# A change to a kernel

A Trainium2 kernel in Tile for eight cores. Each change is traced through the code before it is run; then its result is given, and at the end why.

## The inputs

From the reference program:

~~~python
D_MODEL = 1024
BATCH = 1
SEQ = 256
DEPTH = 2
N_MIXERS = 2
ALPHA = (2 * DEPTH) ** 0.25
BETA = (8 * DEPTH) ** -0.25
LN_EPS = 1e-5
D_FF = 2816
GM_WIDTH = 3 * D_MODEL
GM_CHUNK = 128
GM_GROUPS = 16
GM_GCH = GM_WIDTH // GM_GROUPS
HEAD_DIM = 64
N_HEADS = D_MODEL // HEAD_DIM
N_KV = 4
HPG = N_HEADS // N_KV
CMP_BLOCK = 32
CMP_STRIDE = 16
CMP_HIDDEN = 256
SLC_BLOCK = 64
SLC_TOP = 16
WINDOW = 512
Q_BLOCK = 128
ROPE_THETA = 10000.0
NEG = -1e30
NSA_COLS = N_HEADS * HEAD_DIM + 6 * N_KV * HEAD_DIM + 3 * N_HEADS
kernel_name = 'hybrid_gmlp_nsa_macaron_deepnorm'
_first_inputs = setup_float32
_narrow_inputs = setup_float32
_drawn_inputs = setup_float32
def setup_float32(seed: int = 0) -> dict:
    key = jax.random.key(0)
    kx, k0, k1 = jax.random.split(key, 3)
    out = {'x': jax.random.normal(kx, (BATCH, SEQ, D_MODEL), jnp.float32)}
    out.update(_layer(k0, 'l0_', 0))
    out.update(_layer(k1, 'l1_', 1))
    return out
def setup_float32(seed=0):
    import zlib
    import numpy as np
    out = dict(_first_inputs(seed))
    spreads = {}
    factors = {'l0_ln1_g': 5.372,
     'l0_ln1_b': 5.1,
     'l0_gm_ln_g': 8.0,
     'l0_gm_ln_b': 8.0,
     'l0_ln2_g': 5.856,
     'l0_ln2_b': 5.371,
     'l0_ln3_g': 5.567,
     'l0_ln3_b': 5.403,
     'l1_ln1_g': 5.599,
     'l1_ln1_b': 5.219,
     'l1_nsa_cmp_pe_k': 8.0,
     'l1_nsa_cmp_w1_k': 2.751,
     'l1_nsa_cmp_pe_v': 19.074,
     'l1_ln2_g': 28.674,
     'l1_ln2_b': 27.176,
     'l1_ln3_g': 31.964,
     'l1_ln3_b': 30.361}
    for name, (base, spread) in spreads.items():
        noise = np.random.default_rng([zlib.crc32(name.encode()), seed]).standard_normal(out[name].shape)
        drawn = base * np.exp(spread * noise) if base else spread * noise
        out[name] = __import__('jax').numpy.asarray(drawn.astype(out[name].dtype))
    for name, factor in factors.items():
        out[name] = (out[name] * factor).astype(out[name].dtype)
    return out
def setup_float32(seed=0):
    out = dict(_narrow_inputs(seed))
    wider = {'l1_ln2_g': 4.68, 'l1_ln2_b': 4.68, 'l1_ln3_g': 6.34, 'l1_ln3_b': 6.35}
    for name, times in wider.items():
        mean = out[name].mean()
        out[name] = (mean + times * (out[name] - mean)).astype(out[name].dtype)
    return out
def setup_float32(seed=0):
    import zlib
    import numpy as np
    out = dict(_drawn_inputs(seed))
    spreads = {}
    factors = {}
    for name, (base, spread) in spreads.items():
        noise = np.random.default_rng([zlib.crc32(name.encode()), seed]).standard_normal(out[name].shape)
        drawn = base * np.exp(spread * noise) if base else spread * noise
        out[name] = __import__('jax').numpy.asarray(drawn.astype(out[name].dtype))
    for name, factor in factors.items():
        out[name] = (out[name] * factor).astype(out[name].dtype)
    return out
def setup_inputs():
    return {k: jnp.asarray(v).astype(jnp.bfloat16) for k, v in setup_float32(0).items()}
~~~

## The kernel

This version passes the check below.

~~~python
import math
import ml_dtypes
import numpy as np
import concourse.bass as bass
from concourse import mybir
BF = mybir.dt.bfloat16
FH = mybir.dt.float16
F32 = mybir.dt.float32
ACT = mybir.ActivationFunctionType
ALU = mybir.AluOpType
AX = mybir.AxisListType
ENG = mybir.EngineType
GROUPS = [list(range(8))]
ALPHA = 4.0 ** 0.25
EPS = 1e-5
NSUB = 6
GMW = 3072
CORES = ("core_a", "core_b", "hbm")
def input_shard_spec():
    spec = {}
    for l in (0, 1):
        for f in (1, 2):
            spec[f"l{l}_ffn{f}_w_out"] = (CORES, None)
    spec["l0_gm_ln_g"] = (CORES,)
    spec["l0_gm_ln_b"] = (CORES,)
    spec["l0_gm_w_s"] = (CORES, None, None)
    spec["l0_gm_b_s"] = (CORES, None)
    spec["l0_gm_w_out"] = (CORES, None)
    spec["l1_nsa_w_out"] = (CORES, None)
    return spec
def _consts():
    p = np.arange(128)
    n = np.arange(16)
    eye = np.eye(128, dtype=np.float32)
    causal = np.where(p[None, :] <= p[:, None], 0.0, -1e30).astype(np.float32)
    tril = (p[None, :] <= p[:, None]).astype(np.float32)
    cm = []
    for x in (0, 1):
        ok = ((16 * n + 31)[None, :] <= (128 * x + p)[:, None]) & (n < 15)[None, :]
        cm.append(np.where(ok, 0.0, -1e30).astype(np.float32))
    ce = np.concatenate([eye, 0.5 * eye, 0.25 * eye], axis=1)
    cb = np.concatenate([causal, causal.T, cm[0], cm[1]], axis=1)
    ct = np.zeros((128, 256 + 512 + 32), np.float32)
    ct[0:16, 0:128], ct[0:16, 128:256] = cm[0].T, cm[1].T
    for q in range(4):
        ct[q, 256 + 128 * q:384 + 128 * q] = 1.0
    for q in range(2):
        ct[4 + q, 768 + 16 * q:784 + 16 * q] = 1.0
    bm = ((p[:, None] % 16) == (p[None, :] % 16)).astype(np.float32) / 1024.0
    cs = np.concatenate([bm, np.full((128, 1), -0.5)], axis=1)
    ep = np.zeros((3, 130), np.float32)
    ep[:, 0:128] = 1.0
    left = np.float32(EPS)
    for q in range(3):
        hi = np.float32(ml_dtypes.bfloat16(left))
        ep[q, 129] = hi
        left = np.float32(left - hi)
    freq = (10000.0 ** (-np.arange(32, dtype=np.float32) / np.float32(32))).astype(np.float32)
    cols = []
    for x in (0, 1):
        ang = (128 * x + p).astype(np.float32)[:, None] * freq[None, :]
        c, s = np.cos(ang), np.sin(ang)
        cols += [c, c, -s, s]
    angc = (16 * n + 31).astype(np.float32)[None, :] * freq[p % 32][:, None]
    cols += [np.cos(angc), np.sin(angc)]
    cols.append((p >= 31).astype(np.float32)[:, None])
    cf = np.concatenate(cols, axis=1).astype(np.float32)
    bf = ml_dtypes.bfloat16
    return dict(ce=ce.astype(bf), cb=cb.astype(bf), ct=ct.astype(bf), ep=ep.astype(bf), tr=tril.astype(bf),
                cs=cs.astype(np.float32), cf=cf)
ONCE = {"ra", "rb", "hx", "hq", "gsq", "gz", "wgt", "rr", "k1", "k2"}
ONCE |= {t + x for x in "01" for t in ("part", "gv", "gu", "rt", "qT", "sig", "nm", "nmr", "pT", "pTc", "oT")}
NSA_ORDER = "LALALALAAAhLAAAAAAAABABBBBABAhBAAABgBABBBAA" + "MBBBBLMBBMgBBMBMhNBhBBMCCC" + "CCCNCCCNCCNCCN"
NEED = {0: 0, 1: 3, 2: 11, 3: 17, 4: 26, 5: 35}
PACE = {("R", 0, 0): 4.2, ("G", 0, 0): 1.4, ("R", 0, 1): 2.8, ("S", 1, 0): 3.9, ("G", 0, 1): 1.4, ("R", 1, 0): 1.6, ("G", 1, 0): 1.2, ("S", 1, 1): 4.0,
        ("R", 1, 1): 3.9, ("R", 2, 0): 4.6, ("R", 2, 1): 4.9, ("R", 3, 0): 4.8, ("R", 3, 1): 1.0, ("G", 3, 1): 9}
FFN_AT = {-1: 1, 3: 1, 6: 1, 10: 1, 12: 1}
AT = {0: {0: 1, 1: 1, 4: 1, 8: 1, 10: 1}, 1: {-1: 1, 1: 1, 4: 1, 5: 1, 7: 1, 8: 1}, 2: FFN_AT, 3: FFN_AT, 5: {-1: 1, 13: 1}, (2, 0): {-1: 1, 5: 1, 8: 1, 10: 1, 12: 1}}
class Kern:
    def __init__(self, tc, ins, outs):
        self.tc, self.nc, self.ins, self.out = tc, tc.nc, ins, outs[0]
    def mm(self, out, lhsT, rhs, start, stop):
        return self.nc.tensor.matmul(out, lhsT, rhs, start=start, stop=stop)
    def ps(self, shape, dt=F32, tag="mm"):
        return self.psum[tag].tile(shape, dt, name=tag, tag=tag)
    def wk(self, shape, dt, tag):
        pool = self.work1 if tag in ONCE else self.work
        return pool.tile(shape, dt, name=tag, tag=tag)
    def load(self, out, in_):
        d = self.nc.sync.dma_start(out=out, in_=in_)
        if self.gate is not None:
            info = mybir.DependencyInfo(mybir.DependencyClass.Sync, mybir.DependencyReason.DATA)
            self.tc.add_manual_dep(d.ins, self.gate.ins.name, info, reason="paced load")
    def release(self, budget, gate, upto=0):
        self.gate = gate
        while self.loads and (budget >= self.loads[0][0] - 0.5 or self.nload - len(self.loads) < upto):
            cost, go = self.loads.pop(0)
            go()
            budget -= cost
        self.gate = None
    def ffn_chunks(self, l, f):
        ins, pid = self.ins, self.pid
        src = ins[f"l{l}_ffn{f}_w_in"].rearrange("(a p) f -> p a f", p=128)
        s2 = ins[f"l{l}_ffn{f}_w_out"]
        def win(a, q):
            def go():
                if (a, q) == (0, 0):
                    self.w[f"ffn{l}{f}"] = (self.fw.tile([128, 8, 2, 352], BF, name="wi", tag="wi"),
                                            self.fw.tile([128, 3, 1024], BF, name="wo", tag="wo"))
                wi = self.w[f"ffn{l}{f}"][0]
                self.load(wi[:, a:a + 4, q, :], src[:, a:a + 4, bass.ds(pid * 352 + 2816 * q, 352)])
            return go
        def wo01():
            self.load(self.w[f"ffn{l}{f}"][1][:, 0:2, :], s2[0:256, :].rearrange("(a p) f -> p a f", p=128))
        def wo2():
            self.load(self.w[f"ffn{l}{f}"][1][0:96, 2, :], s2[256:352, :])
        return [(1.1, win(0, 0)), (1.1, win(0, 1)), (1.1, win(4, 0)), (1.1, win(4, 1)), (1.6, wo01), (0.6, wo2)]
    def gm_chunks(self):
        ins, pp, pid = self.ins, self.pers, self.pid
        wv = pp.tile([128, 8, 384], BF, name="gwv")
        wu = pp.tile([128, 8, 384], BF, name="gwu")
        wgo = pp.tile([96, 4, 1024], BF, name="gwo")
        ws = pp.tile([128, 2, 128], BF, name="gws")
        gG = pp.tile([128, 384], BF, name="gG")
        gB = pp.tile([128, 384], BF, name="gB")
        bsr = pp.tile([128, 2, 128], BF, name="bsr")
        self.nc.gpsimd.memset(bsr[:], 0.0)
        src = ins["l0_gm_w_in"].rearrange("(a p) f -> p a f", p=128)
        self.w["gm"] = (wv, wu, wgo, ws, gG, gB, bsr)
        self.small_gm = [
            lambda: (self.load(self.kt["tr"][:], self.kd["tr"][:, :]),
                     self.load(bsr[0:1, :, :], ins["l0_gm_b_s"][:, :].unsqueeze(0))),
            lambda: (self.load(ws[:], ins["l0_gm_w_s"].rearrange("g t s -> t g s")),
                     self.load(gG[:], ins["l0_gm_ln_g"][:].partition_broadcast(128))),
            lambda: None,
            lambda: None,
            lambda: self.load(gB[:], ins["l0_gm_ln_b"][:].partition_broadcast(128))]
        def win(w, a, off):
            return lambda: self.load(w[:, a:a + 4, :], src[:, a:a + 4, bass.ds(pid * 384 + off, 384)])
        return [(1.2, win(wv, 0, 3072)), (1.2, win(wv, 4, 3072)), (1.2, win(wu, 0, 0)), (1.2, win(wu, 4, 0)), (2.4, lambda: self.load(wgo[:], ins["l0_gm_w_out"].rearrange("(a p) f -> p a f", p=96)))]
    def nsa_chunks(self):
        ins, pp, pid = self.ins, self.pers, self.pid
        wn = pp.tile([128, 8, 648], BF, name="wn")
        src = ins["l1_nsa_w_in"].rearrange("(a p) f -> p a f", p=128)
        grp = pid // 2
        w1 = pp.tile([128, 2, 16, 256], BF, name="w1")
        w2 = pp.tile([128, 2, 2, 64], BF, name="w2")
        pe = pp.tile([16, 2, 128], BF, name="pe")
        wno = pp.tile([128, 1024], BF, name="wno")
        self.w["nsa"] = (wn, w1, w2, pe, wno)
        def q():
            self.load(wn[:, :, 0:128], src[:, :, bass.ds(pid * 128, 128)])
            self.load(wn[:, :, 384:390], src[:, :, bass.ds(pid * 6 + 2560, 6)])
        def kv(j, c0):
            return lambda: self.load(wn[:, :, c0:c0 + 64], src[:, :, bass.ds(grp * 64 + 1024 + 256 * j, 64)])
        self.small_nsa = []
        for k, c in enumerate("kv"):
            self.small_nsa += [
                lambda k=k, c=c: self.load(pe[:, k, :], ins[f"l1_nsa_cmp_pe_{c}"].rearrange("(j l) d -> j (l d)", l=2)),
                lambda k=k, c=c: self.load(w2[:, k], ins[f"l1_nsa_cmp_w2_{c}"].rearrange("(b p) d -> p b d", p=128))]
        for c in ("cb", "ct", "cf"):
            self.small_nsa.append(lambda c=c: self.load(self.kt[c][:], self.kd[c][:, :]))
        def cw(k, h):
            s1 = ins[f"l1_nsa_cmp_w1_{'kv'[k]}"].rearrange("(j l) d h -> (l d) j h", l=2)
            return lambda: self.load(w1[:, k, h:h + 8, :], s1[:, h:h + 8, :])
        kvs = [(0.75, kv(j, c0)) for j, c0 in ((0, 392), (1, 520), (2, 128), (4, 192), (3, 256), (5, 320))]
        return [(1.6, cw(0, 0)), (1.6, cw(0, 8))] + kvs[:2] + [(1.9, q)] + kvs[2:] + [(1.6, cw(1, 0)), (1.6, cw(1, 8))] + \
            [(0.8, lambda: self.load(wno[:], ins["l1_nsa_w_out"][:, :]))]
    def lnp_load(self, i, w):
        src = self.ins[f"l{i // 3}_ln{i % 3 + 1}_{w}"].rearrange("(g c) -> g c", c=128)
        self.load(self.lnp[:, 2 * i + "gb".index(w), :], src.unsqueeze(1).broadcast_to([8, 16, 128]))
    def setup(self):
        nc, ins, pp = self.nc, self.ins, self.pers
        self.gate = None
        self.w = {}
        kc = _consts()
        kd = {k: nc.inline_tensor(v, name="k" + k) for k, v in kc.items()}
        self.kd = kd
        kt = {k: pp.tile(list(v.shape), F32 if v.dtype == np.float32 else BF, name="t" + k) for k, v in kc.items()}
        self.kt = kt
        ce, cs, self.cb, self.cf = kt["ce"], kt["cs"], kt["cb"], kt["cf"]
        self.lnp = pp.tile([128, 12, 128], BF, name="lnp")
        xt = pp.tile([128, 2, 1024], BF, name="xt")
        xres = pp.tile([128, 2, 128], BF, name="xres")
        x = ins["x"]
        nc.sync.dma_start(out=xt[:, 0, :], in_=x[0, 0:128, :])
        self.pid = nc.sync.partition_id()
        nc.scalar.dma_start(out=ce[:], in_=kd['ce'][:, :])
        nc.scalar.preload_act_table(ACT.Silu)
        f01 = self.ffn_chunks(0, 1)
        for _, go in f01:
            go()
        nc.sync.dma_start(out=xt[:, 1, :], in_=x[0, 128:256, :])
        for X in (0, 1):
            nc.sync.dma_start(
                out=xres[:, X, :],
                in_=x[0][bass.ds(self.pid * 16 + 128 * X, 16), :].rearrange("t (g c) -> g t c", c=128))
        nc.sync.dma_start(out=cs[:], in_=kd['cs'][:, :])
        nc.sync.dma_start(out=kt['ep'][:], in_=kd['ep'][:, :])
        for w in "gb":
            self.lnp_load(0, w)
        bigs = self.gm_chunks()
        for l, f in ((0, 2), (1, 1)):
            bigs += self.ffn_chunks(l, f)
        bigs += self.nsa_chunks() + self.ffn_chunks(1, 2)
        small = list(self.small_gm)
        for q in range(1, NSUB):
            small += [lambda q=q, w=w: self.lnp_load(q, w) for w in "gb"]
            if q == 2:
                small += self.small_nsa
        self.loads = []
        for c, go in bigs:
            pair = [go] + small[:1]
            small = small[1:]
            self.loads.append((c + 0.2 * (len(pair) - 1), lambda pair=pair: [f() for f in pair]))
        self.nload = len(self.loads)
        self.ident = ce[:, 0:128]
        self.halfI = ce[:, 128:256]
        self.quartI = ce[:, 256:384]
        self.identh = pp.tile([128, 128], FH, name="identh")
        self.causal = self.cb[:, 0:128]
        self.causalT = self.cb[:, 128:256]
        self.cmask = [self.cb[:, 256 + 16 * X:272 + 16 * X] for X in (0, 1)]
        ct = kt["ct"]
        self.cmaskT = [ct[0:16, 128 * X:128 * X + 128] for X in (0, 1)]
        self.rowsel = [ct[:, 256 + 128 * q:384 + 128 * q] for q in range(4)]
        self.rowselc = [ct[:, 768 + 16 * q:784 + 16 * q] for q in range(2)]
        self.tril = kt["tr"][:]
        self.bm = cs[:, 0:128]
        self.mhalf = cs[:, 128:129]
        self.ep1 = kt["ep"][:, 0:128]
        self.epsc = kt["ep"][:, 128:130]
        cf = self.cf
        self.cos = [cf[:, 128 * X:128 * X + 64] for X in (0, 1)]
        self.sin = [cf[:, 128 * X + 64:128 * X + 128] for X in (0, 1)]
        self.cosc = cf[:, 256:272]
        self.sinc = cf[:, 272:288]
        self.anym = cf[:, 288:289]
        def zt(shape, name, dt=BF, val=0.0):
            t = pp.tile(shape, dt, name=name)
            nc.gpsimd.memset(t[:], val)
            return t
        if NSUB > 4:
            self.KC2 = pp.tile([128, 2, 256], BF, name="KC2")
            self.hk = zt([128, 2, 16], "hk", FH)
            self.hv = zt([128, 2, 16], "hv", FH)
            self.Kc = zt([128, 2, 16], "Kc", FH)
            self.VC = zt([16, 65], "VC", BF, 1.0)
            self.nmr = [zt([128, 128], f"nmr{X}") for X in (0, 1)]
            self.KS = zt([128, 2, 2, 256], "KS", FH)
            self.VS = zt([128, 2, 2, 65], "VS", BF, 1.0)
        for t in self.gst:
            nc.gpsimd.memset(t[:, 8, 0:1], 0.0)
            nc.gpsimd.memset(t[:, 8, 1:2], EPS * GMW * GMW)
        warm = pp.tile([128, 512], BF, name="warm")
        nc.vector.memset(warm[:], 0.0)
        self.warm = warm
        self.heat(10)
        nc.vector.tensor_copy(self.identh[:], self.ident)
        self.xt, self.xres = xt, xres
        self.x0T = pp.tile([128, 2, 8, 128], BF, name="x0T")
        self.res = [None, None]
    def heat(self, n):
        wp = self.ps([128, 512])
        for _ in range(n):
            self.mm(wp[:], self.warm[:, 0:128], self.warm[:], True, True)
    def xT0(self, X):
        nc = self.nc
        for h in range(2):
            tp = self.ps([128, 4, 128], BF, "s")
            for g in range(4):
                nc.tensor.transpose(tp[:, g, :], self.xt[:, X, (4 * h + g) * 128:(4 * h + g + 1) * 128], self.ident)
            if h == 0:
                nc.vector.tensor_copy(self.x0T[:, X, 0:4, :], tp[:])
            else:
                nc.scalar.copy(self.x0T[:, X, 4:8, :], tp[:])
    def split_residual(self, xf, X, parts="hl"):
        nc = self.nc
        if "h" in parts:
            hi = self.wk([128, 128], BF, f"rhi{X}")
            lo = self.wk([128, 128], BF, f"rlo{X}")
            nc.scalar.mul(hi[:], xf, ALPHA)
            self.res[X] = (hi, lo)
        if "l" in parts:
            hi, lo = self.res[X]
            nc.vector.scalar_tensor_tensor(lo[:], xf, ALPHA, hi[:], ALU.mult, ALU.subtract)
    def xs(self, i, X, g):
        if i == 0:
            return self.x0T[:, X, g, :]
        a = self.ag[i - 1][X][:, g // 4]
        q = g % 4
        if i in (1, 4):
            return a.rearrange("p r (t g) -> p (r t) g", g=4)[:, :, q]
        return a[:, :, q * 16:(q + 1) * 16]
    def bcast(self, pairs, **kw):
        sem = self.sems[self.nsem]
        self.nsem += 1
        n = sum(self.cc.remote_dma_broadcast_einops(d, s, remote_sem=sem, **kw) for d, s in pairs)
        self.cc.wait_inc(sem, n, acquire=[d for d, _ in pairs])
    def rsdt(self, i):
        return FH if i < 5 else BF
    def rsv(self, i, X):
        ap = self.rs[i][X][:]
        return ap if i < 5 else ap.bitcast(BF)
    def out_proj(self, i, X, terms):
        nc = self.nc
        part = self.wk([128, 1024], self.rsdt(i), f"part{X}")
        o = [self.ps([128, 256]) for _ in range(4)]
        nt = len(terms)
        first = nt - 1 if nt == 3 else nt // 2
        e = 2
        order = [(n, k) for n in range(e) for k in range(first)] + [(n, k) for n in range(e) for k in range(first, nt)]
        order += [(n, k) for n in range(e, 4) for k in range(nt)]
        sem = self.sems[self.nsem]
        self.nsem += 1
        inc = 0
        rs = self.rsv(i, X)
        for q, (n, k) in enumerate(order):
            l, r = terms[k]
            self.mm(o[n][:], l, r[:, n * 256:(n + 1) * 256], k == 0, k == nt - 1)
            if k == nt - 1:
                c = n * 256
                if n % 2 or (n and (i, X) == (4, 0)):
                    g = nc.scalar.copy(part[:, c:c + 256], o[n][:])
                else:
                    nc.vector.tensor_copy(part[:, c:c + 256], o[n][:])
                if n % 2:
                    hf = n // 2
                    inc += self.cc.remote_dma_broadcast_einops(
                        rs[64 * hf:64 * hf + 64], part[:, 512 * hf:512 * hf + 512], remote_sem=sem,
                        rearrange="R (S t) (g c) -> S (g t) R c", sizes={"t": 16, "g": 4})
            if q % 2 and q < len(order) - 1:
                yield
        self.cc.wait_inc(sem, inc, acquire=[rs])
        self.release(PACE.get(("R", i, X), 9), g)
    def hmul(self, h, hT, b, tanh=False):
        nc = self.nc
        m = (128, 128, 96)[b]
        sg = self.wk([128, 128], F32, "sg")
        if tanh:
            nc.scalar.activation(sg[0:m], h[0][0:m], ACT.Tanh, scale=0.5)
            nc.vector.scalar_tensor_tensor(sg[0:m], sg[0:m], 1.0, h[0][0:m], ALU.add, ALU.mult)
            nc.vector.tensor_mul(hT[0:m, b, :], sg[0:m], h[1][0:m])
            return
        nc.scalar.activation(sg[0:m], h[0][0:m], ACT.Silu)
        nc.vector.tensor_mul(hT[0:m, b, :], sg[0:m], h[1][0:m])
    def ffn(self, i, X, l, f):
        wi, wo = self.w[f"ffn{l}{f}"]
        hT = self.wk([128, 3, 128], BF, f"hT{X}")
        for b in range(3):
            m = (128, 128, 96)[b]
            h = [self.ps([128, 128]), self.ps([128, 128])]
            for q in range(2):
                for g in range(8):
                    self.mm(h[q][0:m, :], wi[:, g, q, b * 128:b * 128 + m], self.xs(i, X, g), g == 0, g == 7)
                    if g == 3 or (g == 7 and q == 0):
                        yield
            self.hmul(h, hT, b, i == 5)
            yield
        terms = [(hT[0:m, b, :], wo[0:m, b, :]) for b, m in enumerate((128, 128, 96))]
        yield from self.out_proj(i, X, terms)
    def ffn0_in(self, X, a):
        wi, _ = self.w["ffn01"]
        if a == 0:
            self.h0 = getattr(self, "h0", {})
            self.h0[X] = [self.ps([128, 2, 128], F32, t) for t in (("mm", "mm", "mm"), ("mm", "mm", "y"))[X]]
        for q in range(2):
            for b in range(3):
                m = (128, 128, 96)[b]
                for g in range(a, a + 4):
                    self.mm(self.h0[X][b][0:m, q, :], wi[:, g, q, b * 128:b * 128 + m], self.xs(0, X, g),
                            g == 0 and q == 0, g == 7 and q == 1)
    def ffn0_out(self, X):
        _, wo = self.w["ffn01"]
        hT = self.wk([128, 3, 128], BF, f"hT{X}")
        for b in range(3):
            self.hmul([self.h0[X][b][:, q, :] for q in (0, 1)], hT, b)
        yield from self.out_proj(0, X, [(hT[0:m, b, :], wo[0:m, b, :]) for b, m in enumerate((128, 128, 96))])
    def gm_pre(self):
        nc = self.nc
        wv, wu, wgo, ws, gG, gB, bsr = self.w["gm"]
        wm = self.pers.tile([128, 2, 128], BF, name="gwm")
        self.gwT = self.pers.tile([128, 2, 128], BF, name="gwT")
        for g in range(2):
            nc.vector.tensor_mul(wm[:, g, :], ws[:, g, :], self.tril)
        self.wm = wm
        self.one0 = self.pers.tile([128, 96], BF, name="one0")
        nc.gpsimd.memset(self.one0[:], 0.0)
        nc.gpsimd.memset(self.one0[0:1, :], 1.0)
    def gm_tr(self):
        nc = self.nc
        tp = self.ps([128, 2, 128], BF, "s")
        for g in range(2):
            nc.tensor.transpose(tp[:, g, :], self.wm[:, g, :], self.ident)
        nc.vector.tensor_copy(self.gwT[:], tp[:])
    def gm(self, i, X):
        nc = self.nc
        wv, wu, wgo, ws, gG, gB, bsr = self.w["gm"]
        vp = self.ps([128, 384])
        for g in range(8):
            self.mm(vp[:], self.xs(i, X, g), wv[:, g, :], g == 0, g == 7)
            if g == 3:
                if X == 0:
                    self.gm_pre()
                yield
        v = self.wk([128, 384], F32, f"gv{X}")
        st = self.wk([128, 2], F32, f"gst{X}")
        sq = self.wk([128, 384], F32, "gsq")
        nc.scalar.activation(v[:], vp[:], ACT.Gelu_apprx_tanh, accum_out=st[:, 0:1])
        gt = nc.vector.scalar_tensor_tensor(sq[:], v[:], float(GMW), v[:], ALU.mult, ALU.mult, accum_out=st[:, 1:2])
        self.bcast([(self.gst[X][:, 0:8, :], st[:])], repeat="R p f -> S p R f")
        vg = self.wk([128, 384], FH, "gz")
        nc.gpsimd.tensor_mul(vg[:], v[:], gG[:])
        self.release(PACE[("S", i, X)], gt)
        yield
        u = self.wk([96, 4, 128], F32, f"gu{X}")
        for j in range(4):
            if (j, X) == (1, 0):
                self.gm_tr()
            if j % 2 == 0:
                up = self.ps([96, 2, 128])
            for g in range(8):
                self.mm(up[:, j % 2, :], wu[:, g, j * 96:(j + 1) * 96], self.xs(i, X, g), g == 0, g == 7)
                if j == 2 and g == 3:
                    yield
            if j % 2:
                nc.scalar.activation(u[:, j - 1:j + 1, :], up[:], ACT.Gelu_apprx_tanh)
            if j == 1:
                s2 = self.wk([128, 2], F32, "gs2")
                nc.vector.tensor_reduce(s2[:], self.gst[X][:].rearrange("p r k -> p k r"), AX.X, ALU.add)
                va = self.wk([128, 1], F32, "gva")
                nc.vector.scalar_tensor_tensor(va[:], s2[:, 0:1], s2[:, 0:1], s2[:, 1:2], ALU.mult, ALU.subtract, reverse1=True)
                rs = self.wk([128, 1], F32, "grs")
                nc.gpsimd.tensor_tensor(rs[:], va[:], self.mhalf, ALU.pow)
                ns = self.wk([128, 1], F32, "gns")
                nc.vector.tensor_scalar(ns[:], s2[:, 0:1], -1.0, None, ALU.mult)
            if j == 2:
                wS = self.wk([128, 2, 128], FH, "gwS")
                wM = self.wk([128, 2, 128], FH, "gwM")
                nc.vector.tensor_scalar(wS[:], self.gwT[:], rs[:, 0:1], float(GMW), ALU.mult, ALU.mult)
                nc.vector.tensor_scalar(wM[:], self.gwT[:], rs[:, 0:1], ns[:, 0:1], ALU.mult, ALU.mult)
            if j < 3:
                yield
        sp = self.ps([96, 4, 128])
        for j in range(4):
            cs = slice(j * 96, (j + 1) * 96)
            self.mm(sp[:, j, :], gB[:, cs], self.gwT[:, j // 2, :], j == 0, False)
            self.mm(sp[:, j, :], self.one0[:], bsr[:, j // 2, :], False, False)
        yield
        for j in range(4):
            cs = slice(j * 96, (j + 1) * 96)
            self.mm(sp[:, j, :], vg[:, cs], wS[:, j // 2, :], False, False)
            self.mm(sp[:, j, :], gG[:, cs], wM[:, j // 2, :], False, j == 3)
        yield
        if X == 1:
            nc.scalar.preload_act_table(ACT.Silu)
        uv = self.wk([96, 4, 128], BF, f"guv{X}")
        for j in (0, 2):
            nc.vector.tensor_mul(uv[:, j:j + 2, :], sp[:, j:j + 2, :], u[:, j:j + 2, :])
        self.heat(2)
        yield
        yield from self.out_proj(i, X, [(uv[:, j, :], wgo[:, j, :]) for j in range(4)])
    def nsa_pre(self, part):
        nc, pp = self.nc, self.pers
        wn, w1, w2, pe, wno = self.w["nsa"]
        if part == 0:
            self.peT = pp.tile([128, 2, 16], BF, name="peT")
            self.cbias = pp.tile([128, 4], F32, name="cbias")
            tp = self.ps([128, 2, 16], BF, "s")
            for k in range(2):
                nc.tensor.transpose(tp[:, k, :], pe[:, k, :], self.ident[0:16, 0:16])
            nc.vector.tensor_copy(self.peT[:], tp[:])
            self.w2kd = pp.tile([128, 2, 2, 64], BF, name="w2kd")
            self.w2kr = pp.tile([128, 2, 2, 64], BF, name="w2kr")
            self.w2v = pp.tile([128, 2, 64], BF, name="w2v")
            nc.gpsimd.tensor_scalar(self.w2v[:], w2[:, 1], 0.5, 0.0, ALU.mult, ALU.add)
            for h in range(2):
                nc.gpsimd.tensor_scalar(self.w2kd[:, :, h, :], w2[:, 0], 0.5, 0.0, ALU.mult, ALU.add)
                nc.gpsimd.tensor_scalar(self.w2kr[:, :, h, 0:32], w2[:, 0, :, 32:64], -0.5, 0.0, ALU.mult, ALU.add)
                nc.gpsimd.tensor_scalar(self.w2kr[:, :, h, 32:64], w2[:, 0, :, 0:32], 0.5, 0.0, ALU.mult, ALU.add)
        else:
            for c0 in (392, 520):
                nc.gpsimd.tensor_copy(wn[:, :, c0 + 64:c0 + 128], wn[:, :, c0:c0 + 64])
    def nsa_bias(self, part):
        nc = self.nc
        w1 = self.w["nsa"][1]
        bp = self.ps([128, 2], F32, "s")
        for hb in range(2):
            for j in range(16):
                self.mm(bp[:, hb:hb + 1], w1[:, part, j, hb * 128:(hb + 1) * 128], self.peT[:, part, j:j + 1], j == 0, j == 15)
        nc.vector.tensor_copy(self.cbias[:, 2 * part:2 * part + 2], bp[:])
    def nsa(self, i, X):
        nc = self.nc
        wn, w1, w2, pe, wno = self.w["nsa"]
        pr = self.ps([128, 512])
        for g in range(8):
            self.mm(pr[:, 0:390], self.xs(i, X, g), wn[:, g, 0:390], g == 0, g == 7)
            if g % 4 == 3:
                yield "p"
        rt = self.wk([128, 3, 128], FH, f"rt{X}")
        ra = self.wk([128, 4, 64], F32, "ra")
        rb = self.wk([128, 4, 64], F32, "rb")
        pv = pr[:, 0:256].rearrange("p (h d) -> p h d", d=64)
        cb = self.cos[X].unsqueeze(1).broadcast_to([128, 4, 64])
        sb = self.sin[X].unsqueeze(1).broadcast_to([128, 4, 64])
        nc.vector.tensor_tensor(ra[:], pv, cb, ALU.mult)
        nc.vector.tensor_tensor(rb[:, :, 0:32], pv[:, :, 32:64], sb[:, :, 0:32], ALU.mult)
        nc.vector.tensor_tensor(rb[:, :, 32:64], pv[:, :, 0:32], sb[:, :, 32:64], ALU.mult)
        yield "r"
        nc.vector.tensor_add(rt[:, 0, :].rearrange("p (h d) -> p h d", d=64), ra[:, 0:2, :], rb[:, 0:2, :])
        for h in range(2):
            nc.vector.tensor_add(rt[:, 1:3, 64 * h:64 * h + 64], ra[:, 2:4, :], rb[:, 2:4, :])
        yield "r"
        kc = self.ps([128, 2, 128])
        for k in range(2):
            for g in range(8):
                self.mm(kc[:, k, :], wn[:, g, 392 + 128 * k:520 + 128 * k], self.xs(i, X, g), g == 0, g == 7)
            if k == 0:
                yield "k"
        nc.scalar.copy(self.KC2[0:64, :, 128 * X:128 * X + 128], kc[0:64])
        if X == 0:
            nc.scalar.copy(self.KC2[64:128, :, 0:127], kc[64:128, :, 1:128])
        else:
            nc.scalar.copy(self.KC2[64:128, :, 127:255], kc[64:128])
        yield "v"
        n0, cnt = ((0, 7), (7, 8))[X]
        hp = self.ps([128, 4, 16])
        for k in range(2):
            for hb in range(2):
                for j in range(16):
                    a = 16 * n0 + 2 * j
                    self.mm(hp[:, 2 * k + hb, 0:cnt], w1[:, k, j, hb * 128:(hb + 1) * 128],
                            self.KC2[:, k, a:a + 16 * (cnt - 1) + 1:16], j == 0, j == 15)
            if k == 0:
                nc.scalar.copy(self.VS[:, :, X, 0:64], pr[:, 256:384].rearrange("p (b d) -> p b d", d=64))
                sig = self.wk([128, 3, 2], F32, f"sig{X}")
                nc.scalar.activation(sig[:], pr[:, 384:390].rearrange("p (h b) -> p b h", b=3), ACT.Tanh, scale=0.5)
                nc.gpsimd.tensor_scalar(sig[:], sig[:], 0.5, 0.5, ALU.mult, ALU.add)
                if X == 0:
                    nc.gpsimd.tensor_scalar(sig[:, 0, :], sig[:, 0, :], self.anym, 0.0, ALU.mult, ALU.add)
                yield "c"
                tq = self.ps([128, 128], FH, "s")
                nc.tensor.transpose(tq[:], rt[:, 0, :], self.identh[:])
                tp = self.ps([128, 2, 128], FH)
                for s in range(2):
                    nc.tensor.transpose(tp[:, s, :], rt[:, 1 + s, :], self.identh[:])
                qT = self.wk([128, 128], FH, f"qT{X}")
                nc.scalar.mul(qT[:], tq[:], 0.125)
                ks = slice(128 * X, 128 * X + 128)
                for h in range(2):
                    nc.scalar.copy(self.KS[64 * h:64 * h + 64, :, h, ks], tp[64 * h:64 * h + 64])
                yield "t"
        hx = self.wk([128, 4, 16], F32, "hx")
        hq = self.wk([128, 4, 16], F32, "hq")
        c4 = (slice(None), slice(None), slice(0, cnt))
        nc.vector.tensor_tensor(hx[c4], hp[c4], self.cbias[:].unsqueeze(2).to_broadcast([128, 4, cnt]), ALU.add)
        nc.vector.scalar_tensor_tensor(hq[c4], hx[c4], 0.044715, hx[c4], ALU.mult, ALU.mult)
        nc.vector.scalar_tensor_tensor(hq[c4], hq[c4], 1.0, hx[c4], ALU.add, ALU.mult)
        nc.scalar.activation(hq[c4], hq[c4], ACT.Tanh, scale=0.7978845608028654)
        yield "d"
        nc.vector.scalar_tensor_tensor(self.hk[:, :, n0:n0 + cnt], hq[:, 0:2, 0:cnt], 1.0, hx[:, 0:2, 0:cnt], ALU.add, ALU.mult)
        nc.vector.scalar_tensor_tensor(self.hv[:, :, n0:n0 + cnt], hq[:, 2:4, 0:cnt], 1.0, hx[:, 2:4, 0:cnt], ALU.add, ALU.mult)
        yield "d"
        nk = 128 * (X + 1)
        nm = self.wk([128, 6], BF, f"nm{X}")
        sc = []
        for b in range(2):
            sc.append(self.ps([128, 2, 256]))
            for h in range(2):
                self.mm(sc[b][:, h, 0:nk], qT[:], self.KS[:, b, h, 0:nk], h == 0, False)
            self.mm(sc[b][:, :, nk - 128:nk], self.ident, self.causal.unsqueeze(1).broadcast_to([128, 2, 128]), False, True)
            if b == 0:
                nc.vector.tensor_reduce(nm[:, 0:2], sc[0][:, :, 0:nk], AX.X, ALU.max, negate=True)
                yield "s"
        yield "S"
        pT = self.wk([128, 2, 4, 128], BF, f"pT{X}")
        sTs = {}
        def key_major():
            nc.vector.tensor_reduce(nm[:, 2:4], sc[1][:, :, 0:nk], AX.X, ALU.max, negate=True)
            for kb in range(X, -1, -1):
                sT = sTs[kb] = self.ps([128, 4, 128])
                for b in range(2):
                    for h in range(2):
                        q = 2 * b + h
                        self.mm(sT[:, q, :], self.KS[:, b, h, kb * 128:kb * 128 + 128], qT[:], q == 0, False)
                if kb == X:
                    self.mm(sT[:], self.ident, self.causalT.unsqueeze(1).broadcast_to([128, 4, 128]), False, False)
        if X == 0:
            key_major()
            yield "q"
        ck = self.ps([128, 2, 16])
        for q, wq in enumerate((self.w2kd, self.w2kr)):
            for hb in range(2):
                self.mm(ck[:, q, :], wq[:, hb].rearrange("p h d -> p (h d)"), self.hk[:, hb, :], q == 0 and hb == 0,
                        q == 1 and hb == 1)
        cv = self.ps([16, 64], F32, "s")
        for hb in range(2):
            self.mm(cv[:], self.hv[:, hb, :], self.w2v[:, hb, :], hb == 0, hb == 1)
        k1 = self.wk([128, 16], F32, "k1")
        k2 = self.wk([128, 16], F32, "k2")
        nc.vector.tensor_mul(k1[:], ck[:, 0, :], self.cosc)
        nc.vector.tensor_mul(k2[:], ck[:, 1, :], self.sinc)
        for h in range(2):
            hs = slice(64 * h, 64 * h + 64)
            nc.vector.tensor_add(self.Kc[hs, h, :], k1[hs], k2[hs])
        nc.scalar.copy(self.VC[:, 0:64], cv[:])
        yield "k"
        if X == 1:
            key_major()
            yield "q"
        scc = self.ps([128, 2, 16], F32, "s")
        for h in range(2):
            self.mm(scc[:, h, :], qT[:], self.Kc[:, h, :], h == 0, False)
        self.mm(scc[:], self.ident, self.cmask[X].unsqueeze(1).broadcast_to([128, 2, 16]), False, True)
        nc.vector.tensor_reduce(nm[:, 4:6], scc[:], AX.X, ALU.max, negate=True)
        yield "c"
        nr = self.ps([6, 128], F32, "s")
        self.mm(nr[:], nm[:], self.ident, True, True)
        nmr = self.nmr[X]
        nc.scalar.copy(nmr[0:6, :], nr[:])
        sTc = self.ps([16, 2, 128])
        for h in range(2):
            self.mm(sTc[:, h, :], self.Kc[:, h, :], qT[:], h == 0, False)
        self.mm(sTc[:], self.ident[0:16, 0:16], self.cmaskT[X].unsqueeze(1).broadcast_to([16, 2, 128]), False, False)
        yield "m"
        for kb in range(X, -1, -1):
            for q in range(4):
                self.mm(sTs[kb][:, q, :], self.rowsel[q], nmr[:], False, q == 3)
            nc.scalar.activation(pT[:, kb], sTs[kb][:], ACT.Exp)
            if kb:
                yield "e"
        for h in range(2):
            self.mm(sTc[:, h, :], self.rowselc[h], nmr[:], False, h == 1)
        pTc = self.wk([16, 2, 128], BF, f"pTc{X}")
        nc.scalar.activation(pTc[:], sTc[:], ACT.Exp)
        yield "e"
        o = self.ps([128, 3, 2, 65])
        for kb in range(X, -1, -1):
            for b in range(2):
                for h in range(2):
                    self.mm(o[:, 1 + b, h, :], pT[:, kb, 2 * b + h, :], self.VS[:, b, kb, :], kb == X and b == 0 and h == 0, False)
        yield "o"
        for h in range(2):
            self.mm(o[:, 0, h, :], pTc[:, h, :], self.VC[:], False, h == 1)
        r = self.wk([128, 3, 2], F32, "rr")
        nc.vector.reciprocal(r[:], o[:, :, :, 64])
        nc.vector.tensor_mul(r[:], r[:], sig[:])
        yield "w"
        wo = self.wk([128, 3, 2, 64], FH, "wgt")
        nc.vector.tensor_tensor(wo[:], o[:, :, :, 0:64], r[:].unsqueeze(3).to_broadcast([128, 3, 2, 64]), ALU.mult)
        yield "w"
        op = self.ps([128, 128])
        for b in range(3):
            self.mm(op[:], wo[:, b].rearrange("p h d -> p (h d)"), self.identh[:], b == 0, b == 2)
        oT = self.wk([128, 128], FH, f"oT{X}")
        nc.vector.tensor_copy(oT[:], op[:])
        yield "O"
        yield from self.out_proj(i, X, [(oT[:], wno[:])])
    def ln(self, i, X, last):
        nc = self.nc
        y = self.ps([128, 128], F32, "y")
        hi, lo = self.res[X]
        self.mm(y[:], self.ident, hi[:], True, False)
        self.mm(y[:], self.ident, lo[:], False, False)
        yield
        lam = self.ident if i in (1, 4) else self.quartI if i == 5 else self.halfI
        rs = self.rsv(i, X)
        for r in range(8):
            self.mm(y[:], lam, rs[:, r, :], False, r == 7)
        if last:
            yield
        sums = self.wk([128, 2], F32, "sums")
        nc.scalar.activation(self.wk([128, 128], F32, "ysq")[:], y[:], ACT.Square, accum_out=sums[:, 1:2])
        nc.vector.tensor_reduce(sums[:, 0:1], y[:], AX.X, ALU.add)
        st = self.ps([128, 2], F32, "s")
        self.mm(st[:], self.ep1, self.epsc, True, False)
        yield
        self.mm(st[:], self.bm, sums[:], False, True)
        mu = self.wk([128, 1], F32, "mu")
        nc.vector.tensor_copy(mu[:], st[:, 0:1])
        va = self.wk([128, 1], F32, "va")
        nc.vector.scalar_tensor_tensor(va[:], mu[:], mu[:, 0:1], st[:, 1:2], ALU.mult, ALU.subtract, reverse1=True)
        rstd = self.wk([128, 1], F32, "rstd")
        nc.gpsimd.tensor_tensor(rstd[:], va[:], self.mhalf, ALU.pow)
        z = self.wk([128, 128], F32, "z")
        nc.vector.scalar_tensor_tensor(z[:], y[:], mu[:, 0:1], self.lnp[:, 2 * i, :], ALU.subtract, ALU.mult)
        yield
        xb = self.wk([128, 128], BF if last else FH, "xbl" if last else "xb")
        nc.vector.scalar_tensor_tensor(xb[:], z[:], rstd[:, 0:1], self.lnp[:, 2 * i + 1, :], ALU.mult, ALU.add)
        if last:
            for h, eng in ((0, nc.scalar), (1, nc.sync)):
                c = slice(512 * h, 512 * h + 512)
                self.bcast([(self.fin[X][:, c], xb[64 * h:64 * h + 64, :])], repeat="R (g t) c -> S (R t) (g c)", sizes={"g": 4, "t": 16})
                eng.dma_start(out=self.out[0, X * 128:(X + 1) * 128, c], in_=self.fin[X][:, c])
            return
        if (i, X) == (4, 0):
            self.heat(2)
        yield
        tp = self.ps([128, 128], FH, "s")
        nc.tensor.transpose(tp[:], xb[:], self.identh[:])
        xo = self.wk([128, 2, 64], FH, f"xo{X}")
        tv = tp[:].rearrange("c (h f) -> c h f", h=2)
        if (i, X) == (0, 1):
            gt = nc.scalar.copy(xo[:].rearrange("c h (t g) -> c h g t", g=4), tv.rearrange("c h (g t) -> c h g t", g=4))
        elif i in (0, 3):
            gt = nc.vector.tensor_copy(xo[:].rearrange("c h (t g) -> c h g t", g=4), tv.rearrange("c h (g t) -> c h g t", g=4))
        elif (i, X) in ((1, 0), (4, 1)):
            gt = nc.scalar.copy(xo[:], tv)
        else:
            gt = nc.vector.tensor_copy(xo[:], tv)
        ag = self.ag[i][X]
        self.bcast([(ag[:, h], xo[:, h, :]) for h in (0, 1)], repeat="R p f -> S p R f")
        self.release(PACE.get(("G", i, X), 0), gt)
        yield
        xf = self.wk([128, 128], F32, "xf")
        nc.vector.scalar_tensor_tensor(xf[:], z[:], rstd[:, 0:1], self.lnp[:, 2 * i + 1, :], ALU.mult, ALU.add)
        self.split_residual(xf[:], X)
        yield
    def stage(self, i, X):
        if X == 0:
            self.release(0, None, NEED[i])
        if i == 1:
            return self.gm(i, X)
        if i == 4:
            return self.nsa(i, X)
        return self.ffn(i, X, i // 3, 1 + (i % 3) // 2)
    def run(self):
        nc = self.nc
        def weave(main, side, at):
            for k in [-1] + list(range(99)):
                if k >= 0 and next(main, 0) == 0:
                    break
                for _ in range(at.get(k, 0)):
                    next(side, None)
            for _ in side:
                pass
        last = NSUB - 1
        self.xT0(0)
        self.ffn0_in(0, 0)
        self.ffn0_in(0, 4)
        weave(self.ffn0_out(0), iter(()), {})
        self.split_residual(self.xres[:, 0, :], 0, "h")
        self.xT0(1)
        self.split_residual(self.xres[:, 0, :], 0, "l")
        self.split_residual(self.xres[:, 1, :], 1)
        weave(self.ffn(0, 1, 0, 1), self.ln(0, 0, last == 0), AT[0])
        nc.scalar.preload_act_table(ACT.Gelu_apprx_tanh)
        table = {3: ACT.Exp}
        for i in range(1, NSUB):
            at = AT.get(i)
            if i == 4:
                gens = {"L": self.ln(3, 1, False), "A": self.stage(4, 0), "B": self.stage(4, 1), "M": self.ln(4, 0, last == 4)}
                if last > 4:
                    gens["C"], gens["N"] = self.stage(5, 0), self.ln(4, 1, False)
                for c in NSA_ORDER + "CN" * 30 + "M" * 2:
                    if c in "gh":
                        self.heat(" gh".index(c))
                    elif c in gens:
                        next(gens[c], None)
            else:
                if i == 5:
                    self.heat(2)
                else:
                    weave(self.stage(i, 0), self.ln(i - 1, 1, False), AT.get((i, 0), at))
                if i == 2 and last > 3:
                    self.nsa_pre(0)
                if i == 3 and last > 3:
                    self.release(0, None, 21)
                    self.nsa_pre(1)
                    self.nsa_bias(0)
                weave(self.stage(i, 1), self.ln(i, 0, i == last), at)
                if i == 3 and last > 3:
                    self.release(0, None, 28)
                    self.nsa_bias(1)
            if i in table and i < last:
                nc.scalar.preload_act_table(table[i])
        self.heat(4)
        for _ in self.ln(last, 1, True):
            pass
    def go(self):
        tc, nc = self.tc, self.nc
        with tc.sbuf_pool(name="pers", bufs=1) as self.pers, tc.sbuf_pool(name="work", bufs=2) as self.work, \
                tc.sbuf_pool(name="fw", bufs=3) as self.fw, tc.sbuf_pool(name="work1", bufs=1) as self.work1, \
                tc.psum_pool(name="pmm", bufs=5) as pmm, tc.psum_pool(name="py", bufs=1) as py, \
                tc.psum_pool(name="psm", bufs=2) as psm:
            self.psum = {"mm": pmm, "y": py, "s": psm}
            pp = self.pers
            two = [[pp.tile([128, 8, 128], FH, name=f"rs{i}{X}") for X in (0, 1)] for i in range(2)]
            self.rs = [two[i % 2] for i in range(NSUB)]
            twog = [[pp.tile([128, 2, 8, 64], FH, name=f"ag{i}{X}") for X in (0, 1)] for i in range(2)]
            self.ag = [twog[i % 2] for i in range(NSUB - 1)]
            self.fin = [pp.tile([128, 1024], BF, name=f"fin{X}") for X in (0, 1)]
            self.gst = [pp.tile([128, 9, 2], F32, name=f"gstr{X}") for X in (0, 1)]
            shared = [t[:] for row in two for t in row] + [t[:, h] for row in twog for t in row for h in (0, 1)] + [t[:, 512 * h:512 * h + 512] for t in self.fin for h in (0, 1)]
            n = 4 * NSUB + 2
            if NSUB > 1:
                shared += [t[:, 0:8, :] for t in self.gst]
                n += 2
            with tc.collective(replica_groups=GROUPS, shared_outs=shared, sems=n) as self.cc:
                self.sems, self.nsem = self.cc.sems, 0
                with tc.manual_schedule(engines={ENG.PE, ENG.Activation, ENG.DVE, ENG.Pool, ENG.SP}):
                    self.setup()
                    self.run()
def kernel(tc, ins, outs):
    Kern(tc, ins, outs).go()
~~~

## The check

Each version is built for the chip and then run in the instruction-level simulator with its race detector on. The run must end, and the outputs must be finite and agree with the reference within bounds. A version can fail by a data race, a semaphore race, a deadlock, NaN or inf, wrong values, a read of memory that it has not written, or a refusal by the build. The simulator fills memory that was never written with NaN and refuses most reads of bytes that still belong to an earlier tile. Tile gives a tile its slot at its first write; tiles of one tag take their slots in the order in which the code first writes them, while other ready work may be reordered; a deadlock over slots is found when the kernel is built.

## Change 1, to the kernel above

~~~diff
--- before.py
+++ after.py
@@ -666,16 +666,21 @@
         lam = self.ident if i in (1, 4) else self.quartI if i == 5 else self.halfI
         rs = self.rsv(i, X)
         for r in range(8):
-            self.mm(y[:], lam, rs[:, r, :], False, r == 7)
+            my = self.mm(y[:], lam, rs[:, r, :], False, r == 7)
         if last:
             yield
         sums = self.wk([128, 2], F32, "sums")
-        nc.scalar.activation(self.wk([128, 128], F32, "ysq")[:], y[:], ACT.Square, accum_out=sums[:, 1:2])
-        nc.vector.tensor_reduce(sums[:, 0:1], y[:], AX.X, ALU.add)
+        sq = nc.scalar.activation(self.wk([128, 128], F32, "ysq")[:], y[:], ACT.Square, accum_out=sums[:, 1:2])
+        sm = nc.vector.tensor_reduce(sums[:, 0:1], y[:], AX.X, ALU.add)
+        info = mybir.DependencyInfo(mybir.DependencyClass.Sync, mybir.DependencyReason.DATA)
+        self.tc.add_manual_dep(sm.ins, my.ins.name, info, reason="reads the sum")
+        self.tc.declare_no_dep(sm.ins, sq.ins, reason="the two write separate columns")
         st = self.ps([128, 2], F32, "s")
         self.mm(st[:], self.ep1, self.epsc, True, False)
         yield
-        self.mm(st[:], self.bm, sums[:], False, True)
+        mt = self.mm(st[:], self.bm, sums[:], False, True)
+        for d in (sq, sm):
+            self.tc.add_manual_dep(mt.ins, d.ins.name, info, reason="both columns are read")
         mu = self.wk([128, 1], F32, "mu")
         nc.vector.tensor_copy(mu[:], st[:, 0:1])
         va = self.wk([128, 1], F32, "va")
~~~

### Trace

1. The diff, hunk by hunk, all in `ln`.
   - `my = self.mm(y[:], lam, rs[:, r, :], False, r == 7)`: keeps a handle; after the loop `my` is the r=7 matmul into the PSUM tile `y` (tag "y", `py`, one slot).
   - `sq = nc.scalar.activation(...)`: a handle on the ScalarE square, which reads `y` and writes `ysq` and `sums[:, 1:2]`.
   - `sm = nc.vector.tensor_reduce(...)`: a handle on the VectorE sum, which reads `y` and writes `sums[:, 0:1]`.
   - `add_manual_dep(sm.ins, my.ins.name, ...)`: a Sync edge, `sm` after `my`.
   - `declare_no_dep(sm.ins, sq.ins, ...)`: takes away the edge between `sm` and `sq`.
   - `mt = self.mm(st[:], self.bm, sums[:], ...)` with Sync edges to `sq` and `sm`.
   - No shape, tag, tile size or semaphore count changes.

2. The handle `my`. Does the name survive the loop bound to the right instruction? `self.mm` returns `nc.tensor.matmul(...)`. The loop runs r = 0, 1, ..., 7, so `my` ends as r = 7, the one that stops the group. TensorE matmuls start and complete in program order, by the Trainium skill's TensorE page, so waiting for r = 7 covers the `hi` and `lo` matmuls and r = 0..6. When `last` holds, the `yield` comes between `my` and `sq`, and the local keeps its value. The edge points to an earlier instruction, so it forms no cycle. The sum cannot be taken over a partial `y`.

3. The columns of `sums`. Tile `sums` is [128, 2] F32: `sm` writes bytes 0-3 of each partition and `sq`'s `accum_out` writes bytes 4-7. `ysq` is a tile of its own. The stated reason, "the two write separate columns", is true of this SBUF tile. In SBUF the two writes need no order between them.

4. The reader of `sums`. Could `mt` read a column too early? It reads both columns, and `for d in (sq, sm)` gives it a Sync edge to each. Even if dropping `sm`-`sq` took a transitive path away, both producers are named. Closed by that loop.

5. Slot reuse of `sums`. The tag is not in `ONCE`, so it lives in `work` with bufs=2. The tile of the third `ln` takes the slot of the first. `sq` is the first writer in the code and takes the slot. Could `sm`, no longer behind `sq`, overwrite column 0 before the old `mt` has read it? `sm` waits for `my` of its own `ln`, a TensorE instruction. The old `mt` precedes that matmul on the same queue, and matmuls complete in order, so the old read has finished. The old `sm` is on VectorE, and `my`'s completion follows the old `mt`, which followed the old `sm`. No old access is left.

6. The other reads of `y`. `z` reads `y[:]` on VectorE and takes `mu[:, 0:1]`; `mu` comes from `st[:, 0:1]`, which needs `mt`, which now waits for `sq` and `sm`. So `z` follows both. The next `y` tile has to wait for the one slot of `py`, whose release depends on all accessors, `sq` included. Nothing changes there.

7. The pair `sq` and `sm` on `y` itself. The declaration covers two instructions, not only their outputs. What else did the edge between them carry?
   - `y` is [128, 128] F32: 512 bytes per partition, in one 2 KiB bank, over partitions 0-127, so all four quadrants.
   - `sq` reads `y[:]` on ScalarE: all 128 partitions of that bank.
   - `sm` reads `y[:]` on VectorE: the same 128 partitions of the same bank.
   - Before the change, Tile serialised any same-bank pair of two engines, and the same-bank pair here is exactly `sm` behind `sq`.
   - The Trainium skill's PSUM page says that the bank and quadrant may not be accessed by two engines at once, reads against reads included, and that the hardware does not stall: it raises `PSUM_COLLISION`, and readers mostly get wrong data.

8. Does some other line still order the two reads? Candidates:
   - `sm` waits for `my`. `sq` reads what `my` wrote and waits for it too. This gives both the same starting point and no order between them.
   - `mt` waits for both, which joins them only afterwards.
   - The `ep1` matmul into `st` waits for neither.
   - ScalarE and VectorE have separate queues. `sq` is on the first and `sm` on the second, and no printed instruction between them hands anything across.

   No printed line orders them.

9. Do they overlap in time? Take `ln(0, 0)`, the first trip. Once r = 7 completes, both are eligible. By the Trainium skill's cycle table for PSUM sources, the ScalarE op takes about 172 + 128 = 300 cycles at 1.2 GHz, 250 ns; the VectorE op about 120 + 128 = 248 cycles at 0.96 GHz, 258 ns. Unless one engine is held up by some 250 ns of earlier work, the windows lie on top of each other. `ln` runs 12 times (i = 0..5, X = 0, 1), and in the tail, `ln(last, 1, True)`, both engines have little else to do. A middle trip such as `ln(2, 0)`, woven with `ffn(2, 1, ...)`, may be skewed by `hmul`, but nothing makes that skew certain.

10. Remaining places. Operands: `accum_out`, `tensor_reduce` and the matmul are the same as before, so engine and memory rules are untouched. Deadlock: every new edge goes from a later instruction to an earlier one. Semaphores of the collective: `self.nsem` is not touched. Numbers: with the bank conflict set aside, the values are unchanged.

11. Weighing. The added edges replace the data order carefully: `my` before `sm`, both before `mt`, old slots covered. What they do not replace is the order on the PSUM bank of `y`, which the declaration drops because its reason looks at the outputs alone. The fault would be met at the first `ln`, ahead of any wrong value. The remaining doubt is whether the detector counts two reads of one bank as a conflict. The forecast is a data race in the form of a PSUM bank conflict between ScalarE and VectorE.

Verdict before the run: it fails with a data race (chance of passing: 23 in 100).

### Result

The version failed with a data race.

~~~text
concourse.bass_interp.WorkerRaceCondition: Worker process crashed during simulation: 1 (exit code 1), 3 (exit code 1), 4 (exit code 1), 5 (exit code 1), 6 (exit code 1), 7 (exit code 1), 8 (exit code 1)
Worker 1 raised bass_rust.PsumBankConflict: PSUM bank conflict (core 0): DVE READ(y_343) and the earlier Activation READ(y_343) both use PSUM bank 5, partitions 0-31, and nothing orders them: the earlier instruction is Activation instruction #11 and engine DVE is only synchronized with Activation instructions through #10. Two engines may not access one 2048-byte PSUM bank within the same 32-partition quadrant at the same time, reads included and whether or not their bytes overlap (here partitions 0-127 on Activation and 0-127 on DVE): the bank is one single-ported RAM per partition and the har [cut]
Prior Instruction I-360 : ACT Activation wait:S[PE_88]>=104 out=[dt.float32@ysq_359_set:[[128, 128], [1, 128]], dt.float32@sums_358_set+1:[[2, 128], [1, 1]]] in=[dt.float32@y_343_set:[[128, 128], [1, 128]], 0, 1, 0] func=ActivationFunctionType.Square  update:S[Activation_88]++1 layer=timed_kernel
Current Instruction I-361 : DVE TensorReduce wait:S[PE_88]>=104 out=[dt.float32@sums_358_set:[[2, 128], [1, 1]]] in=[dt.float32@y_343_set:[[128, 128], [1, 128]]] op=AluOpType.add axis=AxisListType.X  update:S[DVE_88]++1 layer=timed_kernel
Prior Instruction Traceback:
File "kernel.py", line 810, in kernel
Kern(tc, ins, outs).go()
File "kernel.py", line 808, in go
self.run()
File "kernel.py", line 751, in run
~~~

## Why change 1 failed

Another version passed the same check. Against the failing version (the hunks that bear on the fault; 3 others are left out):

~~~diff
--- before.py
+++ after.py
@@ -666,21 +667,16 @@
         lam = self.ident if i in (1, 4) else self.quartI if i == 5 else self.halfI
         rs = self.rsv(i, X)
         for r in range(8):
-            my = self.mm(y[:], lam, rs[:, r, :], False, r == 7)
+            self.mm(y[:], lam, rs[:, r, :], False, r == 7)
         if last:
             yield
         sums = self.wk([128, 2], F32, "sums")
-        sq = nc.scalar.activation(self.wk([128, 128], F32, "ysq")[:], y[:], ACT.Square, accum_out=sums[:, 1:2])
-        sm = nc.vector.tensor_reduce(sums[:, 0:1], y[:], AX.X, ALU.add)
-        info = mybir.DependencyInfo(mybir.DependencyClass.Sync, mybir.DependencyReason.DATA)
-        self.tc.add_manual_dep(sm.ins, my.ins.name, info, reason="reads the sum")
-        self.tc.declare_no_dep(sm.ins, sq.ins, reason="the two write separate columns")
+        nc.scalar.activation(self.wk([128, 128], F32, "ysq")[:], y[:], ACT.Square, accum_out=sums[:, 1:2])
+        nc.vector.tensor_reduce(sums[:, 0:1], y[:], AX.X, ALU.add)
         st = self.ps([128, 2], F32, "s")
         self.mm(st[:], self.ep1, self.epsc, True, False)
         yield
-        mt = self.mm(st[:], self.bm, sums[:], False, True)
-        for d in (sq, sm):
-            self.tc.add_manual_dep(mt.ins, d.ins.name, info, reason="both columns are read")
+        self.mm(st[:], self.bm, sums[:], False, True)
         mu = self.wk([128, 1], F32, "mu")
         nc.vector.tensor_copy(mu[:], st[:, 0:1])
         va = self.wk([128, 1], F32, "va")
~~~

The fault is `self.tc.declare_no_dep(sm.ins, sq.ins, reason="the two write separate columns")`. The reason is true of `sums`: `sq` writes column 1 and `sm` column 0. But both also read `y[:]`, a [128, 128] F32 tile inside one PSUM bank, on partitions 0-127.

Without the declaration Tile's bank tracker puts `sm` behind `sq`. With it, I-360 (Activation) and I-361 (DVE) both wait only for `S[PE_88]>=104` and have no order between them. The message says that DVE "is only synchronized with Activation instructions through #10", and the square is #11, so the checker reports a conflict on bank 5. The added edges do not help: `my` gives both reads a common start, and `mt` joins them afterwards.

In the repair the line `nc.vector.tensor_reduce(sums[:, 0:1], y[:], AX.X, ALU.add)` stands again without the declaration, so Tile orders the two reads. That is a cure. The same two reads stand in the passing kernel, where that automatic order protected them.

The deciding rule is in the message and in the Trainium skill's PSUM page: two engines may not access one bank and quadrant at once, reads included. The page measured ScalarE-read with VectorE-read as an error on every execute of overlapping streams, with mostly wrong data. By that page, a chip would raise the error, and mostly return wrong data, whenever the reads overlap; this kernel was not run on one.

The trace in hindsight. The forecast was right. Step 7 decided it, by asking what else the declared pair touched besides `sums`; step 8 then ruled out every other ordering line, and the two identical waits on `S[PE_88]>=104` bear that out. Recounted: 300 cycles at 1.2 GHz are 250 ns, 248 at 0.96 GHz are about 258 ns, and `ln` is called 12 times. The doubt in step 11, whether two reads of one bank count, is settled by "reads included". That the reported pair belongs to the first `ln` is shown by the traceback's frame at line 751 in `run`, the weave with `self.ln(0, 0, last == 0)`. Step 9's overlap in time is an estimate, not run; the checker needed only the missing order.

To carry over. When a change declares two instructions on different engines independent, compare all their operands, reads as well as writes: a shared PSUM bank and quadrant needs an order even if both only read it. An edge from a common producer or to a common consumer does not give that order.
